# A change to a kernel

A Trainium2 kernel in raw Bass. Each change is traced through the code before it is run; then its result is given, and at the end why.

## The inputs

From the reference program:

~~~python
D_MODEL = 2048
BATCH = 1
SEQ = 256
DEPTH = 1
MLSTM_HEADS = 8
MLSTM_QK_DIM = D_MODEL // 16
MLSTM_V_DIM = D_MODEL // 8
MLSTM_QK_WIDTH = MLSTM_HEADS * MLSTM_QK_DIM
MLSTM_WIDTH = MLSTM_HEADS * MLSTM_V_DIM
CHUNK = 128
CONV_WIDTH = D_MODEL
CONV_K = 3
D_FF = ((8 * D_MODEL // 3 + 255) // 256) * 256
EPS = 1e-6
IN_SIZES = (MLSTM_QK_WIDTH, MLSTM_QK_WIDTH, MLSTM_WIDTH, MLSTM_WIDTH,
            MLSTM_HEADS, MLSTM_HEADS,
            CONV_WIDTH, CONV_WIDTH, CONV_WIDTH,
            D_MODEL, D_MODEL)
IN_WIDTH = sum(IN_SIZES)
kernel_name = "hybrid_mlstm_shortconv_gated_block"
_drawn_inputs = setup_inputs
def setup_inputs(seed: int = 0) -> dict:
    key = jax.random.key(seed)
    ks = jax.random.split(key, 16)
    f32 = jnp.float32
    nrm = lambda k, shape, scale: (jax.random.normal(k, shape, f32) * scale).astype(f32)
    x = jax.random.normal(ks[0], (BATCH, SEQ, D_MODEL), f32)
    norm_mix = 1.0 + nrm(ks[1], (DEPTH, D_MODEL), 0.02)
    w_in = nrm(ks[2], (DEPTH, D_MODEL, IN_WIDTH), D_MODEL ** -0.5)
    b_igate = nrm(ks[3], (DEPTH, MLSTM_HEADS), 0.1)
    b_fgate = (jnp.linspace(3.0, 6.0, MLSTM_HEADS, dtype=f32)[None, :]
               + nrm(ks[4], (DEPTH, MLSTM_HEADS), 0.1))
    conv_w = nrm(ks[5], (DEPTH, CONV_K, CONV_WIDTH), CONV_K ** -0.5)
    mh_norm = 1.0 + nrm(ks[6], (DEPTH, MLSTM_WIDTH), 0.02)
    w_branch_a = nrm(ks[7], (DEPTH, MLSTM_WIDTH, D_MODEL), MLSTM_WIDTH ** -0.5)
    w_branch_b = nrm(ks[8], (DEPTH, CONV_WIDTH, D_MODEL), CONV_WIDTH ** -0.5)
    w_out = nrm(ks[9], (DEPTH, D_MODEL, D_MODEL), D_MODEL ** -0.5)
    norm_ffn = 1.0 + nrm(ks[10], (DEPTH, D_MODEL), 0.02)
    w_gate = nrm(ks[11], (DEPTH, D_MODEL, D_FF), D_MODEL ** -0.5)
    w_up = nrm(ks[12], (DEPTH, D_MODEL, D_FF), D_MODEL ** -0.5)
    w_down = nrm(ks[13], (DEPTH, D_FF, D_MODEL), D_FF ** -0.5)
    norm_final = 1.0 + nrm(ks[14], (D_MODEL,), 0.02)
    return {"x": x, "norm_mix": norm_mix, "w_in": w_in, "b_igate": b_igate, "b_fgate": b_fgate,
            "conv_w": conv_w, "mh_norm": mh_norm, "w_branch_a": w_branch_a,
            "w_branch_b": w_branch_b, "w_out": w_out, "norm_ffn": norm_ffn,
            "w_gate": w_gate, "w_up": w_up, "w_down": w_down, "norm_final": norm_final}
def setup_inputs(seed=0):
    import zlib
    import numpy as np
    out = dict(_drawn_inputs(seed))
    spreads = {}
    factors = {'b_igate': 64.0, 'mh_norm': 8.0, 'norm_ffn': 4.4, 'norm_final': 7.775}
    for name, (base, spread) in spreads.items():
        noise = np.random.default_rng([zlib.crc32(name.encode()), seed]).standard_normal(out[name].shape)
        drawn = base * np.exp(spread * noise) if base else spread * noise
        out[name] = __import__('jax').numpy.asarray(drawn.astype(out[name].dtype))
    for name, factor in factors.items():
        out[name] = (out[name] * factor).astype(out[name].dtype)
    return out
~~~

## The kernel

This version passes the check below. Parts that the changes do not touch are left out, as marked.

~~~python
from contextlib import ExitStack
import numpy as np
import concourse.bass as bass
from concourse import mybir
ALU = mybir.AluOpType
ACT = mybir.ActivationFunctionType
AX = mybir.AxisListType
F32 = mybir.dt.float32
F32R = mybir.dt.float32r
P = 128
COLS = 512
RAW_SLOTS = 4
SPLIT_SLOTS = 2
KB = 4
MASKED = -1e30
EVEN = 112
STEPS = "SsSsSsSs"
PAIR_OF = (0, 2, 1, 3, 4, 6, 5, 7)
LAST_S = 6
PLAIN_OF = (2, 2)
FRONT_S = (((2, 4, 6),) * 3 + ((4, 6),) + ((2, 4, 6),) * 2 + ((4, 6),) * 2 + ((2, 4, 6),) * 4 + ((4, 6),) * 4)
FRONT = 3
FRONT_BANKS = [{n: at + k for at, names in ((p % 2 * 4, ("P2", "Q3", "Q4", "E")),
                                            (4 - p % 2 * 4, ("P1", "P6", "P7", "Q5")))
                for k, n in enumerate(names)} for p in range(len(FRONT_S))]
FORM_STEPS_X = (2, 4, 6)
FIRST_BANKS = ((4, 5), (6, 7))
# ... lines 28 to 34 stand in the diff
    main, other = (0, 4) if odd else (4, 0)
    names = ("P2", "Q5", "Q3", "Q4")
    others = ("P1", "P6", "P7", "FREE")
    return {n: main + k for k, n in enumerate(names)} | {n: other + k for k, n in enumerate(others)}
def starts(turn):
    return isinstance(turn, int) and turn == 0
class Chunk:
    def __init__(self, at, turn=0, stride=0):
        self.at, self.turn, self.stride = at, turn, stride
    def count(self, more):
        return self.at + more + self.turn * self.stride
    def landed(self, other=0):
        return 16 * ((self.at - other) // RAW_SLOTS + 1) + self.turn * (16 * self.stride // RAW_SLOTS)
    def next(self):
        return Chunk(self.at + 1, self.turn, self.stride)
    @property
    def raw(self):
        return self.at % RAW_SLOTS
    @property
    def split(self):
        return self.at % SPLIT_SLOTS
def hybrid_block(nc, x, x_tiles, gains, w_in, w_gates, b_gates, conv_w, w_branch_a, w_branch_b,
                 w_out, w_gate, w_up, w_down, norm_final, out):
    _, SEQ, D = x.shape
    H = b_gates.shape[0]
    DK, DV = D // 16, D // 8
    CHUNK = 128
    RT = SEQ // P
    KC = D // P
    F = w_gate.shape[2]
    FC = F // P
    NB = D // COLS
    FB = F // COLS
# ... lines 68 to 70 left out
    assert RT == 2 and CHUNK == P and DK == P and KC == 16 and NB == 4 and TAPS == 3
# ... lines 72 to 84 left out
    G_DOWN = G_FFN + 2 * FB * BC
# ... lines 86 to 99 left out
    with ExitStack() as ctx:
        BASE = -(-nc.sbuf_base // 64) * 64
        CH = KB * COLS * 4
        AT = KC * SEQ * 4
        RING = BASE
        R1 = RING + (RAW_SLOTS + 2 * SPLIT_SLOTS) * CH
        R2 = R1 + 2 * AT
        R3 = R2 + 2 * AT
        Z = R3 + 2 * AT
        def at(name, shape, dt, offset):
            return nc.alloc_sbuf_tensor_at(name, shape, dt, offset=offset)
# ... lines 111 to 113 left out
        xT_hi, xT_lo = at("xT_hi", [P, KC, SEQ], F32R, R1), at("xT_lo", [P, KC, SEQ], F32R, R1 + AT)
# ... lines 115 to 132 left out
        s = R1
# ... lines 134 to 144 left out
        assert s + 8192 <= R2 + AT and FC * SEQ * 4 == 2 * AT + 12288
# ... lines 146 to 186 left out
        c_cx = [at(f"c_cx{b}", [P, RT, COLS], F32, o) for b, o in enumerate((R2 + 8192, R2 + AT + 12288))]
        nat_of, cb_of = [nat, nat, nat, cb], [cb, cb, cb2, cb3]
        last_tap = at("last_tap", [P, COLS], F32, R3 + 30720)
        taps_of = [taps] * TURNS + [taps[0:2] + [last_tap]] * (NB - TURNS)
        gate_a = [late1, late2, nat, cb2]
        gate_b = [cb, cb3] + [at(f"gate_b{n}", [P, RT, COLS], F32, o) for n, o in ((2, R3 + 12288), (3, R3 + AT + 12288))]
        assert VX + 24576 <= 2 * AT + 12288
        c_pair = [[c_x[:, 0], c_x[:, 1]]] * FRONT + [[t[:] for t in c] for c in (
            (cb2, cb3), (nat, cb), c_cx, (nat, cb2), (cb, cb3), gate_a[0:2], gate_a[2:4], gate_b[0:2], gate_b[2:4])]
        y_t = (at("y_t_hi", [P, 3 * COLS], F32R, R1), at("y_t_lo", [P, 3 * COLS], F32R, R1 + 6144),
               at("y_t_raw", [P, 3, COLS], F32, R1 + 12288))
        y_forms_at = (at("y_form_hi", [P, 2, 4, P], F32R, R1 + 18432), at("y_form_lo", [P, 2, 4, P], F32R, R1 + 22528))
        cu_pick, cu_form_raw = at("cu_pick", [P, 2, 2, SEQ], F32, R1), at("cu_form_raw", [P, 2, 4, P], F32, R1 + 6144)
        hm_pick, hm_form_raw = at("hm_pick", [P, 2, 2, SEQ], F32, Z), at("hm_form_raw", [P, 2, 4, P], F32, Z + 4096)
        c_b = [[at(f"c_b{n}{b}", [P, RT, COLS], F32, o) for b, o in enumerate(offsets)]
               for n, offsets in enumerate(((R3 + AT, R3 + AT + 4096), (Z, Z + VX // 2)))]
        c_a = [at(f"c_a{b}", [P, RT, COLS], F32, R2 + AT + 4096 * b) for b in range(2)]
        y_b = gate_b[0:2] + [at(f"y_b{n}", [P, RT, COLS], F32, R2 + AT + 4096 * n) for n in (2, 3)]
        GATES_AT = FRONT + 3
        GATED = GATES_AT + 6
        c_pair += [[t[:] for t in c] for c in (*c_b, c_a, c_a)]
        t_pair = [(t_hi_x, t_lo_x, t_raw_x)] * FRONT + [late_t] * 9 + [y_t] * 4
        form_pair = [(x_form_hi, x_form_lo)] * FRONT + [late_forms] * 9 + [y_forms_at] * 4
        tile_pair = [(xT_hi, xT_lo)] * GATED + [(cuT_hi, cuT_lo)] * 2 + [(hmT_hi, hmT_lo)] * 2
        mT_hi = at("mT_hi", [P, KC, SEQ], F32R, R2)
        mT_lo = at("mT_lo", [P, 3 * KB, SEQ], F32R, Z)
        mT_lo_end = at("mT_lo_end", [P, KB, SEQ], F32R, R1 + 34 * P * 4)
# ... lines 214 to 228 stand in the diff
        ident = at("ident", [P, P], F32, s)
        causal = at("causal", [P, P], F32, s + 512)
        vecT = at("vecT", [P, 96], F32, s + 1024)
        ones = at("ones", [64, P], F32R, s + 1408)
        cols = at("cols", [P, 6, H], F32, s + 1920)
        head_cols = at("head_cols", [P, 2, 6], F32, s + 2112)
        gate_bias = at("gate_bias", [H, 2], F32, s + 2176)
        half = at("half", [P, 2 * H], F32, s + 2208)
        ss = at("ss", [P, 2 * H], F32, s + 2272)
        rstd = at("rstd", [P, 2 * H], F32, s + 2336)
        ss1 = at("ss1", [P, RT, NB], F32, s + 2400)
        ssx = at("ssx", [P, 2, RT], F32, s + 2432)
        r_x = at("r_x", [P, 2, RT], F32, s + 2464)
        den = at("den", [P, 4], F32, s + 2496)
        sums = at("sums", [P, RT], F32, s + 2528)
        pick = at("pick", [64, H], F32, s + 2560)
        ss_y = at("ss_y", [P, RT, NB + 1], F32, s + 2592)
        assert s + 2632 <= nc.sbuf_usable_end, (s + 2632, nc.sbuf_usable_end)
        A_IN, WK, INT, EMC = 0, 2, 3, 4
        V_MIX, V_MH, V_FN, V_END = 0, KC, 2 * KC, 3 * KC
        ps = ctx.enter_context(nc.psum_tensor("ps", [P, 8, COLS], F32))
        def sem(name):
            return ctx.enter_context(nc.semaphore(name))
        second_landed, second_hi, first_lo = sem("second_landed"), sem("second_hi"), sem("first_lo")
        raw_landed = [sem(f"raw_landed{n}") for n in range(RAW_SLOTS)]
        first_landed, half_hi = [sem(f"first_landed{u}") for u in range(2)], sem("half_hi")
        hi_split, lo_split = sem("hi_split"), sem("lo_split")
        hi_used, lo_used = sem("hi_used"), sem("lo_used")
# ... lines 257 to 260 left out
        x_again, final_landed, stored = sem("x_again"), sem("final_landed"), [sem("stored0"), sem("stored1")]
# ... lines 262 to 290 left out
        down_form_step, down_form_hi_done, down_form_lo_done = (sem("down_form_step"), sem("down_form_hi_done"),
                                                                sem("down_form_lo_done"))
        extra_out = sem("extra_out")
        x_picked, x_form_step, x_form_hi_done, x_form_lo_done = (sem("x_picked"), sem("x_form_step"),
                                                                 sem("x_form_hi_done"), sem("x_form_lo_done"))
        late_form_step, y_form_step = sem("late_form_step"), sem("y_form_step")
        xp1_out, x_extra, x_main = sem("xp1_out"), sem("x_extra"), sem("x_main")
        down_done, y_sum, y_squared, y_total = sem("down_done"), sem("y_sum"), sem("y_squared"), sem("y_total")
        eps_set, y_rstd, y_gained = sem("eps_set"), sem("y_rstd"), sem("y_gained")
        y_left, y_right, stored_left = sem("y_left"), sem("y_right"), sem("stored_left")
        block = ctx.enter_context(nc.Block())
        GRP_HM, GRP_M, GRP_F = 0, NB, 2 * NB
        HI_HM, HI_M = 0, NB * KB
        S_TURNS = STEPS.count("S")
        S_BEFORE = [STEPS[:j].count("S") for j in range(2 * BC)]
        T_STEPS = 3
        FORM_STEPS = (0, 5, 10)
        FIRST_S = STEPS.index("S")
        FORM_AT = (0, 12, 24)
        F_BLOCKS = NB - 1
        FRONT_AT = ((G_QK + 2 * BC, G_V, G_V + 2 * BC) +
                    tuple(G_CONV + 3 * TURNS * BC + 2 * BC * n for n in range(3)) + tuple(G_O + 2 * BC * n for n in range(6)) +
                    tuple(G_Y + 2 * BC * n for n in range(4)))
        PAIRS = len(FRONT_AT)
        T_FRONT = sum(len(s) for s in FRONT_S)
        X_EXTRA = X_MAIN = 4
        def front_turns(p, j):
            return sum(len(s) for s in FRONT_S[:p]) + FRONT_S[p].index(j)
        def front_s_before(p, j):
# ... lines 320 to 338 stand in the diff
        @block.sync
        def _(sp):
            def load(chunk, source, ks=KB):
                if not (isinstance(chunk.turn, int) and chunk.count(0) < RAW_SLOTS):
                    sp.wait_ge(lo_split, chunk.count(1 - RAW_SLOTS))
                dst = w_raw[:, chunk.raw, :]
                if len(source.shape) == 3:
                    dst = dst.rearrange("p (k n) -> p k n", k=ks)
                sp.dma_start(dst, source).then_inc(raw_landed[chunk.raw], 16)
            def load_block(at_chunk, turn, stride, w, col):
                for q in range(BC):
                    load(Chunk(at_chunk + q, turn, stride), w[:, q * KB:(q + 1) * KB, bass.ds(col, COLS)])
            def load_xT(j):
                sp.dma_start(xT_raw[:, 2 * j:2 * j + 2, :], x_tiles[:, 2 * j:2 * j + 2, :]).then_inc(xT_landed[j], 16)
            sp.dma_start(vecT[:, 0:V_END], gains).then_inc(gains_landed, 16)
            load_xT(0)
            sp.dma_start(w_raw[:, 0, CH // 8:CH // 4], w_in_k[:, 1, C_QK:C_QK + 2 * COLS]).then_inc(raw_landed[0], 16)
            for j in range(1, 2 * BC):
                load_xT(j)
                if j == 1:
                    for k in range(2):
                        sp.dma_start(w_raw[:, 1, k * CH // 8:(k + 1) * CH // 8],
                                     w_in_k[:, 2 + k, C_QK:C_QK + 2 * COLS]).then_inc((second_landed, raw_landed[1])[k], 16)
                else:
                    load(Chunk(G_QK + j), w_in_k[:, 2 * j:2 * j + 2, C_QK:C_QK + 2 * COLS], 2)
                if j == RAW_SLOTS - 1:
                    sp.dma_start(wg_raw[:], w_gates).then_inc(wg_landed, 16)
# ... lines 366 to 386 left out
                for n, c in enumerate((C_CB, C_CC, C_CX)):
                    load_block(G_CONV + (3 * i + n) * BC, 0, 0, w_in_k, c + i * COLS)
                load_taps(i)
            for n, c in enumerate((C_CB, C_CC, C_CX)):
                load_x_pair(FRONT + n, c + 2 * COLS)
                if n == 1:
                    load_taps(TURNS)
            for n, c in enumerate((C_O, C_O + 2 * COLS, C_GA, C_GA + 2 * COLS, C_GB, C_GB + 2 * COLS)):
                load_x_pair(GATES_AT + n, c)
            for n, (w, c) in enumerate(((w_b_k, 0), (w_b_k, 2 * COLS), (w_a_k, 0), (w_a_k, 2 * COLS))):
                load_x_pair(GATED + n, c, w)
            load_block(G_OUT, 0, 0, w_out_k, 0)
            load(Chunk(G_OUT + BC), w_out_k[:, 0:KB, COLS:2 * COLS])
            sp.wait_ge(m_done, NB)
            sp.dma_start(x1[:], x_rows).then_inc(x_again, 16)
            for q in range(1, BC):
                load(Chunk(G_OUT + BC + q), w_out_k[:, q * KB:(q + 1) * KB, COLS:2 * COLS])
            with sp.Fori(2, NB) as i:
                load_block(G_OUT, i, BC, w_out_k, i * COLS)
            halves = lambda w: w.rearrange("p (h k) n -> p h k n", h=2)
            raw_units = w_raw[:].rearrange("p s (h u n) -> p s h u n", h=2, u=2)
            def load_pair(i):
                for j in range(2 * BC):
                    c = Chunk(G_FFN + j, i, 2 * BC)
                    sp.wait_ge(lo_split, c.count(1 - RAW_SLOTS))
                    for u, w in ((1, w_gate_k), (0, w_up_k)):
                        sp.dma_start(raw_units[:, c.raw, :, u, :],
# ... lines 414 to 420 stand in the diff
                             w_down_k[:, k:k + 2, col:col + 2 * COLS]).then_inc(raw_landed[chunk.raw], 16)
            with sp.Fori(0, FB) as i:
                load_pair(i)
            for c in range(2 * DN):
                load_down(c)
                if c == DN + 9:
                    sp.wait_ge(lo_used, G_DOWN + DN + 4)
                    sp.dma_start(g_final[:],
                                 norm_final.rearrange("(a n) -> a n", a=1).to_broadcast([P, D])).then_inc(
                                     final_landed, 16)
            for r in range(RT):
                for n in range(NB // 2):
                    c = (NB // 2 + n) * COLS
                    if r == 0:
                        sp.wait_ge(y_left, n + 1)
                        sp.dma_start(out_rows[:, r, n * COLS:(n + 1) * COLS],
                                     y[:, r, n * COLS:(n + 1) * COLS]).then_inc(stored[0], 16)
                    sp.wait_ge(y_right, r * (NB // 2) + n + 1)
                    sp.dma_start(out_rows[:, r, c:c + COLS], y[:, r, c:c + COLS]).then_inc(stored[r], 16)
            sp.wait_ge(stored[0], 16 * NB)
            sp.wait_ge(stored[1], 16 * NB // 2)
            sp.wait_ge(stored_left, 16)
        @block.gpsimd
        def _(pool):
            pool.memset(ident[:], 0.0).then_inc(setup, 1)
            pool.memset(causal[:], 0.0).then_inc(setup, 1)
            pool.wait_ge(setup, 2)
# ... lines 448 to 479 left out
            pool.wait_ge(cols_ready, 1)
            stage(0)
            pool.wait_ge(act_out, A_CONV)
            pool.memset(late1[0:1, 0, :], 0.0).then_inc(late_zero, 1)
            pool.memset(late2[0:2, 0, :], 0.0).then_inc(late_zero, 1)
            with pool.Fori(1, NB) as i:
                stage(i)
            def late_x_forms():
                steps = lambda t: t[:].bitcast(F32).rearrange("p (g k) t -> p g k t", g=4)[:, 1:4, 0:2, :]
                nc.gpsimd.tensor_tensor(out=late_pick[:], in0=steps(xT_hi), in1=steps(xT_lo),
                                        op=ALU.add).then_inc(late_form_step, 1)
                pool.wait_ge(late_form_step, 1)
                for n in range(2):
                    nc.gpsimd.tensor_tensor(out=late_form_raw[:, :, n, :], in0=late_pick[:, :, 0, n * P:(n + 1) * P],
                                            in1=late_pick[:, :, n, P:2 * P] if n else late_pick[:, :, 0, P:2 * P],
                                            op=ALU.subtract).then_inc(late_form_step, 1)
                pool.wait_ge(late_form_step, 3)
                nc.gpsimd.tensor_tensor(out=late_form_raw[:, :, 2, :], in0=late_form_raw[:, :, 1, :],
                                        in1=late_pick[:, :, 0, 0:P], op=ALU.subtract).then_inc(late_form_step, 1)
                pool.wait_ge(late_form_step, 4)
                nc.gpsimd.tensor_tensor(out=late_form_raw[:, :, 3, :], in0=late_form_raw[:, :, 2, :],
                                        in1=late_pick[:, :, 1, 0:P], op=ALU.add).then_inc(late_form_step, 1)
            pool.wait_ge(staged, 2 * NB)
            late_x_forms()
            pool.wait_ge(h_squared, RT * H)
            rstd_of(h_mean, ss[:], ss[:], rstd[:], 1, DV, h_rstd)
# ... lines 506 to 512 stand in the diff
                    pool.wait_ge(act_out_of, 2 * FB - 2)
                if d >= 2:
                    pool.wait_ge(down_form_lo_done, d - 1)
                nc.gpsimd.tensor_tensor(out=raw[:, 0:2, :], in0=actT[:, k, :].rearrange("p (a t) -> p a t", a=2),
                                        in1=actT[:, k:k + 2, P:2 * P], op=ALU.subtract).then_inc(down_form_step, 1)
                pool.wait_ge(down_form_step, 3 * d + 1)
                nc.gpsimd.tensor_tensor(out=raw[:, 2, :], in0=raw[:, 1, :], in1=actT[:, k, 0:P],
                                        op=ALU.subtract).then_inc(down_form_step, 1)
                pool.wait_ge(down_form_step, 3 * d + 2)
                nc.gpsimd.tensor_tensor(out=raw[:, 3, :], in0=raw[:, 2, :], in1=actT[:, k + 1, 0:P],
                                        op=ALU.add).then_inc(down_form_step, 1)
            for d in range(ND):
                down_forms(d)
            for r in range(RT):
                pool.wait_ge(y_total, r + 1)
                nc.gpsimd.tensor_tensor(out=r_x[:, 0, r:r + 1], in0=sums[:, r:r + 1], in1=half[:, 0:1],
                                        op=ALU.pow).then_inc(y_rstd, 1)
        @block.scalar
        def _(act):
            copy = lambda o, i, **kw: nc.scalar.activation(o, i, ACT.Copy, **kw)
            def split(chunk, landed=None):
                if landed is None:
                    act.wait_ge(raw_landed[chunk.raw], chunk.landed(2 * FB * BC if chunk.at >= G_DOWN else 0))
                else:
                    act.wait_ge(*landed)
                if not (isinstance(chunk.turn, int) and chunk.count(0) < SPLIT_SLOTS):
# ... lines 539 to 784 left out
            def pair_split(j, i):
# ... lines 786 to 789 left out
                before = T_FRONT + S_BEFORE[j] + i * S_TURNS
# ... lines 791 to 797 left out
            def first_split(i):
                before = T_FRONT + S_BEFORE[FIRST_S] + i * S_TURNS
# ... lines 800 to 849 left out
                banks = pair_banks(odd)
                for j in range(2 * BC):
                    if j == LAST_S + 1:
                        if not last:
                            first_split(i + 1)
                        act.wait_ge(lo_used, Chunk(G_FFN + LAST_S, i, 2 * BC).count(1))
                        if not first:
                            act.wait_ge(dve_out, V_FFN + i)
                        if first:
                            act.wait_ge(x1_rstd, 1)
                        copy(c_gate[:, 0, :], ps[:, banks["P1"], :]).then_inc(p1_out, 1)
                    if j < 2 * BC - 1:
                        pair_split(j + 1, i)
                    elif last:
                        split(Chunk(G_DOWN))
                        stage(0)
                    else:
                        pair_split(FIRST_S, i + 1)
                    if not first and j == 0:
                        silu(i - 1, 0)
                        silu(i - 1, 1)
                    if not first and j in (5, 6):
                        act_taken(i - 1, j - 5, banks["FREE"])
                    if first and j in (1, 2):
                        f_high(NB - 1, NB, 2, j - 1)
                    if first and j == 2:
                        forms_high(1, form_raw1, FORM_AT[1], FORM_AT[2] - FORM_AT[1])
# ... lines 877 to 890 stand in the diff
                    act.wait_ge(t_step, turns * T_STEPS + T_STEPS)
                    act.wait_ge(lo_used, s_chunk_before(c).count(1))
                    copy(t_hi[:], t_raw[:].rearrange("p u n -> p (u n)")).then_inc(t_hi_done, 1)
                split(chunk)
                stage(c)
            def squares(r, n, at_sum):
                act.wait_ge(y_sum, at_sum)
                nc.scalar.activation(sq_y[:, n % 2], x1[:, r, n * COLS:(n + 1) * COLS], ACT.Square,
                                     scale=float(D) ** -0.5, accum_out=ss_y[:, r, n:n + 1]).then_inc(y_squared, 1)
            def scaled(r, n):
                part = y[:, r, n * COLS:(n + 1) * COLS]
                copy(part, part, scale=r_x[:, 0, r:r + 1]).then_inc(y_left, 1)
            ffn_turn(0, False)
            with act.Fori(0, FB // 2 - 1) as i:
                ffn_turn(i * 2 + 1, True)
                ffn_turn(i * 2 + 2, False)
            ffn_turn(FB - 2, True)
            ffn_turn(FB - 1, False, last=True)
            for c in range(2 * DN):
                g, s = c // DN, c % DN
                if c + 1 < 2 * DN:
                    down_split(c + 1)
                if s == D_LAST + 1:
                    act.wait_ge(lo_used, down_chunk(c).count(0))
                    if g > 0:
                        act.wait_ge(extra_out, g * EXTRA_STEPS)
                    copy(c_gate[:, 0, :], ps[:, DOWN_BANKS[g]["P1"], :]).then_inc(p1_out, 1)
                if c == 0:
                    for r in range(RT):
                        silu(FB - 1, r)
                if c == 2:
                    for h in range(2):
                        act_taken(FB - 1, h, DOWN_BANKS[0][("P7", "Q5")[h]])
                if g == 1 and s in (10, 11):
                    r = s - 10
                    if r == 0:
                        act.wait_ge(lo_used, down_chunk(c).count(0))
# ... lines 928 to 947 left out
        def _(dve):
# ... lines 949 to 1157 left out
            def head_step(step):
# ... lines 1159 to 1173 left out
                STEPS = 7
# ... lines 1175 to 1346 left out
            def pair_split(j, i):
# ... lines 1348 to 1351 left out
                before = T_FRONT + S_BEFORE[j] + i * S_TURNS
# ... lines 1353 to 1359 left out
            def weight_sums(j, i):
                c = Chunk(G_FFN + j, i, 2 * BC)
                before = T_FRONT + S_BEFORE[j] + i * S_TURNS
# ... lines 1363 to 1366 left out
            def down_sums(c):
                chunk = down_chunk(c)
                dve.wait_ge(raw_landed[chunk.raw], chunk.landed(2 * FB * BC))
# ... lines 1370 to 1378 left out
            def forms(g, raw, plain):
                a, b = f_raw[g], f_raw[g + 2]
                sums = KB - plain
                at_s, at_p = slice(0, sums), slice(sums, KB)
                s1, s2, s4 = (raw[:, KB + plain + k * sums:KB + plain + (k + 1) * sums, :] for k in range(3))
                top, low = slice(0, P), slice(P, 2 * P)
                if sums:
                    V.tensor_tensor(s1, a[:, at_s, low], b[:, at_s, low], ALU.subtract).then_inc(form_step, 1)
                V.tensor_tensor(raw[:, 0:KB, :], a[:, :, top], a[:, :, low], ALU.subtract).then_inc(form_step, 1)
                if sums:
                    dve.wait_ge(form_step, FORM_STEPS[g] + 1)
                    V.tensor_tensor(s2, s1, a[:, at_s, top], ALU.subtract).then_inc(form_step, 1)
                V.tensor_tensor(raw[:, KB:KB + plain, :], b[:, at_p, top], b[:, at_p, low],
                                ALU.subtract).then_inc(form_step, 1)
                if sums:
                    dve.wait_ge(form_step, FORM_STEPS[g] + 3)
                    V.tensor_tensor(s4, s2, b[:, at_s, top], ALU.add).then_inc(form_step, 1)
# ... lines 1396 to 1403 left out
            for n in range(NB):
                for q in range(BC):
# ... lines 1406 to 1419 left out
                    if n == NB - 1 and q == 1:
                        forms(0, form_raw0, PLAIN_OF[0])
# ... lines 1422 to 1436 left out
            def ffn_turn(i, odd, last=False):
                first = starts(i)
                banks = pair_banks(odd)
                for j in range(2 * BC):
# ... lines 1441 to 1455 left out
                    if first and j == 2:
                        f_low(NB - 1, NB, 2, 1)
                        forms(1, form_raw1, PLAIN_OF[1])
# ... lines 1459 to 1463 left out
                        pair_split(j + 1, i)
                    elif last:
                        stage(0)
                        split(Chunk(G_DOWN))
                    if first and j == 0:
                        dve.wait_ge(x1_squared, RT * NB)
                        V.tensor_reduce(sums[:], ss1[:], axis=AX.X, op=ALU.add).then_inc(x1_summed, 1)
                    if first and j == 1:
                        f_low(NB - 1, NB, 2, 0)
                    if not first and j == 3:
                        swiglu(i - 1)
                def add(n, out, name, in1, op):
                    if n < 4:
                        dve.wait_ge(bank_done, i * 3 + n)
                    else:
                        dve.wait_ge(lo_used, Chunk(G_FFN + 2 * BC - 1, i, 2 * BC).count(1))
                    V.tensor_tensor(out, ps[:, banks[name], :], in1, op).then_inc(c_step, 1)
                add(1, c_gate[:, 0, :], "P2", c_gate[:, 0, :], ALU.add)
                if not last:
                    pair_split(FIRST_S, i + 1)
                dve.wait_ge(u_step, i * 2 + 2)
                add(2, c_up[:, 0, :], "Q5", c_up[:, 0, :], ALU.subtract)
                add(2, c_up[:, 1, :], "Q5", c_gate[:, 1, :], ALU.subtract)
                dve.wait_ge(c_step, i * 5 + 2)
                add(3, c_up[:, 0, :], "Q3", c_up[:, 0, :], ALU.add)
                add(4, c_gate[:, 1, :], "Q4", c_gate[:, 1, :], ALU.add)
            def stage(c):
# ... lines 1491 to 1504 stand in the diff
                    dve.wait_ge(t_hi_done, down_turns(c) + 1)
                    V.tensor_tensor(t_lo[:], t_raw[:].rearrange("p u n -> p (u n)"), t_hi[:].bitcast(F32),
                                    ALU.subtract).then_inc(t_lo_done, 1)
                split(down_chunk(c))
            block_of = lambda t, r, n: t[:, r, n * COLS:(n + 1) * COLS]
            def take_extra(g, part):
                banks = DOWN_BANKS[g]
                first, second = 2 * g, 2 * g + 1
                done = g * EXTRA_STEPS
                bank = lambda name: ps[:, banks[name], :]
                if part == 0:
                    dve.wait_ge(lo_used, down_chunk(g * DN + D_LAST).count(1))
                    dve.wait_ge(act_turned, 2 * FB)
                    for r in range(RT):
                        V.tensor_tensor(block_of(x1, r, first), bank("Q5"), block_of(x1, r, first),
                                        ALU.add).then_inc(extra_out, 1)
                elif part == 1:
                    dve.wait_ge(p1_out, FB + g + 1)
                    V.tensor_tensor(c_up[:, 0, :], bank("P6"), c_gate[:, 0, :], ALU.add).then_inc(extra_out, 1)
                    dve.wait_ge(extra_out, done + 3)
                    V.tensor_tensor(c_gate[:, 1, :], bank("P7"), c_up[:, 0, :], ALU.add).then_inc(extra_out, 1)
                else:
                    dve.wait_ge(extra_out, done + 4)
                    V.tensor_tensor(block_of(x1, 0, second), block_of(x1, 0, second), c_gate[:, 0, :],
                                    ALU.add).then_inc(extra_out, 1)
                    V.tensor_tensor(block_of(x1, 0, first), block_of(x1, 0, first), c_up[:, 0, :],
# ... lines 1531 to 1541 left out
            with dve.Fori(0, FB // 2 - 1) as i:
                ffn_turn(i * 2 + 1, True)
                ffn_turn(i * 2 + 2, False)
            ffn_turn(FB - 2, True)
            ffn_turn(FB - 1, False, last=True)
            for c in range(2 * DN):
                g, s = c // DN, c % DN
                if is_down_s(c + 2):
                    down_sums(c + 2)
                if c + 1 < 2 * DN:
                    down_split(c + 1)
                if c == 0:
                    swiglu(FB - 1)
                if D_LAST < s <= D_LAST + 3:
                    take_extra(g, s - D_LAST - 1)
                if c == DN:
                    dve.wait_ge(lo_used, down_chunk(c).count(0))
# ... lines 1559 to 1561 left out
                if g == 1 and s in (14, 17):
                    r = (14, 17).index(s)
# ... lines 1564 to 1591 left out
        def _(pe):
# ... lines 1593 to 1636 left out
            E_SUMS = (("P1", "A11", 1), ("P6", "S2", 0), ("P7", "D1", 5), ("P2", "A12", 3), ("Q5", "S1", 4),
                      ("Q3", "S4", 2), ("Q4", "A22", 6))
            E_PLAIN = (("P2", "A11", 1), ("P2", "A12", 3), ("Q3", "A11", 0), ("Q3", "A12", 2),
                       ("Q4", "A21", 1), ("Q4", "A22", 3), ("E", "A21", 0), ("E", "A22", 2))
            EXTRA = ("P1", "P6", "P7", "Q5")
            def front_step(p, j):
# ... lines 1643 to 1645 left out
                def tile(part, name):
# ... lines 1647 to 1649 left out
                    n = ("D1", "S1", "S2", "S4").index(name)
                    return form_pair[p][part][:, FORM_STEPS_X.index(j) - (p >= GATED), n, :]
# ... lines 1652 to 1659 left out
                begun = set()
                for name, t, u in parts:
                    begins = name not in begun and j == (s_steps[0] if name in EXTRA else 0)
                    begun.add(name)
# ... lines 1664 to 1667 left out
                for n, (name, t, u) in enumerate(parts):
                    ends = (j == (s_steps[-1] if name in EXTRA else 2 * BC - 1) and
# ... lines 1670 to 1878 left out
            def tile_of(part, c, name):
                f, form = ((fT_hi, form_hi), (fT_lo, form_lo))[part]
# ... lines 1881 to 1887 left out
                n = FORM_AT[g] + {"D1": k, "D2": KB + p_at, "S1": KB + plain + s_at,
                                  "S2": KB + plain + sums + s_at, "S4": KB + plain + 2 * sums + s_at}[name]
                return form[:, n, :] if n < FORMS else (more_hi, more_lo)[part][:, n - FORMS, :]
            SUMS = (("P1", "A11", 1), ("P6", "S2", 0), ("P7", "D1", 5), ("P2", "A12", 3), ("Q5", "S1", 4),
                    ("Q3", "S4", 2), ("Q4", "A22", 6))
            PLAIN = (("P2", "A11", 1), ("P2", "A12", 3), ("Q5", "A21", 0), ("Q5", "A22", 2),
                     ("Q3", "D1", 0), ("Q3", "D2", 2), ("Q4", "A21", 1), ("Q4", "A22", 3))
            def first_step(c, parts, extra, high, low, i, turns):
# ... lines 1896 to 1898 left out
                for part in own:
                    high(part)
                pe.wait_ge(t_hi_done, turns)
                for part in of_sums:
                    high(part)
# ... lines 1904 to 1909 left out
                for part, added in zip(late, (1, 3, 4)):
# ... lines 1911 to 1914 left out
                    last = high(part)
# ... lines 1916 to 1919 left out
            def pair_step(j, i, odd):
# ... lines 1921 to 1930 left out
                def high(part):
                    name, tile, u = part
                    T.matmul(ps[:, banks[name], :], tile_of(0, k, tile), moving(0, u),
                             start=begins(name) and part is own(name)[0], stop=False)
                    return T.matmul(ps[:, banks[name], :], tile_of(1, k, tile), moving(0, u), start=False, stop=False)
# ... lines 1936 to 1940 left out
                turns = T_FRONT + S_BEFORE[j] + i * S_TURNS + 1
                if j == FIRST_S:
                    first_step(c, parts, extra, high, low, i, turns)
# ... lines 1944 to 1946 left out
                if j == 2 * BC - 1:
                    pe.wait_ge(lo_split, c.count(1))
                    for name in dict.fromkeys(p[0] for p in parts):
                        for part in own(name):
                            last = high(part)
# ... lines 1952 to 1957 left out
                for part in parts:
                    last = high(part)
# ... lines 1960 to 1965 left out
                first = starts(i)
                free = pair_banks(odd)["FREE"]
                for j in range(2 * BC):
                    if first and j == 0:
                        pe.wait_ge(dve_out, V_FFN - 1)
                        pe.wait_ge(f_lo_done, F_BLOCKS)
                        pe.wait_ge(form_lo_done, 1)
                    if first and j == KB:
                        pe.wait_ge(f_lo_done, F_BLOCKS + 2)
                        pe.wait_ge(form_lo_done, 2)
                    if not first and j == 0:
                        pe.wait_ge(u_step, i * 2)
                    pair_step(j, i, odd)
                    if first and j in (0, 1):
                        pe.wait_ge(dve_out, V_FFN)
                        pe.wait_ge(f_raw_done, F_BLOCKS + j)
                        turn_half(x1[:, :, (NB - 1) * COLS:NB * COLS], j, free, f_turned)
                    if not first and j in (4, 5):
                        turn_act(i - 1, j - 4, free)
            ffn_turn(0, False)
            with pe.Fori(0, FB // 2) as i:
                ffn_turn(i * 2 + 1, True)
                ffn_turn(i * 2 + 2, False)
            def down_operands(c):
                chunk = down_chunk(c)
                banks = DOWN_BANKS[c // DN]
                def tile(part, name):
# ... lines 1993 to 2000 stand in the diff
                    return (t_hi, t_lo)[half][:, (u - 4) * COLS:(u - 3) * COLS]
                def high(part, start=False):
                    name, t, u = part
                    T.matmul(ps[:, banks[name], :], tile(0, t), moving(0, u), start=start, stop=False)
                    return T.matmul(ps[:, banks[name], :], tile(1, t), moving(0, u), start=False, stop=False)
                def low(part, stop=False):
                    name, t, u = part
                    return T.matmul(ps[:, banks[name], :], tile(0, t), moving(1, u), start=False, stop=stop)
                return high, low
            def down(c):
                g, s = c // DN, c % DN
                chunk = down_chunk(c)
                high, low = down_operands(c)
                parts = E_SUMS if is_down_s(c) else E_PLAIN
# ... lines 2015 to 2026 stand in the diff
                for n, part in enumerate(parts):
                    name = part[0]
                    ends = s == (D_LAST if name in EXTRA else DN - 1)
                    last = low(part, ends and name not in [p[0] for p in parts[n + 1:]])
                last.then_inc(lo_used, 1)
            for c in range(2 * DN - 2):
# ... lines 2033 to 2043 stand in the diff
                    pe.wait_ge(dve_out, V_FFN + FB)
                    for h in range(2):
                        turn_half(c_up, h, DOWN_BANKS[0][("P7", "Q5")[h]], act_turned)
            for r in range(RT):
                own = E_PLAIN[4 * r:4 * r + 4]
                for c in (2 * DN - 2, 2 * DN - 1):
                    chunk = down_chunk(c)
                    high, low = down_operands(c)
                    if r == 0:
                        pe.wait_ge(hi_split, chunk.count(1))
                        pe.wait_ge(a_lo_staged, c + 1)
                    if c < 2 * DN - 1:
                        for part in own:
                            high(part)
                        if r == 0:
                            pe.wait_ge(lo_split, chunk.count(1))
                        for part in own:
                            low(part)
                        continue
                    for b in range(2):
                        for part in own[2 * b:2 * b + 2]:
                            high(part)
                        if r == 0 and b == 0:
                            pe.wait_ge(lo_split, chunk.count(1))
                        low(own[2 * b])
                        low(own[2 * b + 1], stop=True).then_inc(down_done, 1)
_INS = ["x", "x_tiles", "gains", "w_in", "w_gates", "b_gates", "conv_w", "w_branch_a", "w_branch_b",
# ... lines 2071 to 2095 left out
~~~

## The check

Each version is built for the chip and then run in the instruction-level simulator with its race detector on. The run must end, and the outputs must be finite and agree with the reference within bounds. A version can fail by a data race, a semaphore race, a deadlock, NaN or inf, wrong values, a read of memory that it has not written, or a refusal by the build. The simulator fills memory that was never written with NaN and refuses most reads of bytes that still belong to an earlier tile.

## Change 1, to the kernel above

~~~diff
--- before.py
+++ after.py
@@ -28,7 +28,8 @@
 CONV_BANKS = (4, 6, 0)
 TURNS = 2
 HEAD_STEPS = 6
-DOWN_S = (3, 6, 8, 11, 13, 16, 18)
+DOWN_S = ((3, 6, 9, 12, 15, 18), (3, 5, 7, 9, 11, 13, 15, 18))
+DOWN_FORMS = DOWN_S[0] + (20, 21)
 DOWN_BANKS = [{n: at + k for at, names in ((4 * g, ("P2", "Q3", "Q4", "E")), (4 - 4 * g, ("P1", "P6", "P7", "Q5")))
                for k, n in enumerate(names)} for g in range(2)]
 def pair_banks(odd):
@@ -214,15 +215,15 @@
         sq_x1 = at("sq_x1", [P, COLS], F32, LATE + AT)
         form_raw1 = at("form_raw1", [P, 12, P], F32, LATE)
         a_hi, a_lo = at("a_hi", [P, 2, 2, SEQ], F32R, LATE_F), at("a_lo", [P, 2, 2, SEQ], F32R, LATE_F + AT)
-        ND = len(DOWN_S)
+        ND = len(DOWN_FORMS)
         down_form_hi, down_form_lo = ([at(f"down_form_{n}{d}", [P, 4, P], F32R, LATE_F + h * AT + 4096 + 2048 * d if d < 6
-                                          else R1 + 4096 + 2048 * h) for d in range(ND)]
+                                          else R1 + 4096 * (d - 5) + 2048 * h) for d in range(ND)]
                                       for h, n in enumerate(["hi", "lo"]))
         down_form_raw = at("down_form_raw", [P, 2, 4, P], F32, R1)
-        assert ND <= 7
+        assert len(DOWN_S[1]) == ND == 8
         g_final = at("g_final", [P, D], F32, LATE)
         y = at("y", [P, RT, D], F32, LATE + D * 4)
-        sq_y = at("sq_y", [P, 2, COLS], F32, R1)
+        sq_y = at("sq_y", [P, 2, COLS], F32, R1 + 12288)
         CONST = Z + 2 * AT + 12288
         assert s + 2 * 1056 <= CONST, (s, CONST)
         s = CONST
@@ -320,19 +321,26 @@
             d = FRONT_S[p].index(j)
             return Chunk(FRONT_AT[p] + FRONT_S[p][d - 1] if d else FRONT_AT[p - 1] + FRONT_S[p - 1][-1])
         DN = FC // 2
-        D_LAST = DOWN_S[-1]
+        D_LAST = DOWN_S[0][-1]
+        rest = [[k for k in range(DN) if k not in forms] for forms in (DOWN_S[0], DOWN_FORMS)]
+        DOWN_K = [[DOWN_FORMS[at_s.index(s)] if s in at_s else left.pop(0) for s in range(DN)]
+                  for at_s, left in zip(DOWN_S, rest)]
         EXTRA_STEPS, MAIN_STEPS = 8, 4
         def down_chunk(c):
             return Chunk(G_DOWN + c)
         def is_down_s(c):
-            return c < 2 * DN and c % DN in DOWN_S
+            return c < 2 * DN and c % DN in DOWN_S[c // DN]
+        def down_form(c):
+            return DOWN_S[c // DN].index(c % DN)
+        def forms_new(c):
+            return c < DN or down_form(c) >= len(DOWN_S[0])
         def down_turns(c):
-            return T_FRONT + S_TURNS * FB + c // DN * ND + DOWN_S.index(c % DN)
+            return T_FRONT + S_TURNS * FB + c // DN * len(DOWN_S[0]) + down_form(c)
         def s_chunk_before(c):
-            if c == DOWN_S[0]:
+            if c == DOWN_S[0][0]:
                 return Chunk(G_FFN + LAST_S, FB - 1, 2 * BC)
-            d = DOWN_S.index(c % DN)
-            return down_chunk(c // DN * DN + DOWN_S[d - 1] if d else DN * (c // DN - 1) + D_LAST)
+            d = down_form(c)
+            return down_chunk(c // DN * DN + DOWN_S[c // DN][d - 1] if d else DN * (c // DN - 1) + D_LAST)
         def units(half):
             w = w_hi if half == 0 else w_lo
             return w[:].rearrange("p s (u n) -> p s u n", u=4)
@@ -414,7 +422,7 @@
                                      halves(w)[:, :, PAIR_OF[j], bass.ds(i * COLS, COLS)]).then_inc(
                                          pair_landed[c.raw], 16)
             def load_down(c):
-                k, col = c % DN * 2, c // DN * 2 * COLS
+                k, col = 2 * DOWN_K[c // DN][c % DN], c // DN * 2 * COLS
                 chunk = down_chunk(c)
                 sp.wait_ge(lo_split, chunk.count(1 - RAW_SLOTS))
                 sp.dma_start(w_raw[:, chunk.raw, :].rearrange("p (k n) -> p k n", k=2),
@@ -506,7 +514,7 @@
             pool.wait_ge(x1_summed, 1)
             rstd_of(x1_mean, sums[:], sums[:], r_x[:, 1, :], 1, D, x1_rstd)
             def down_forms(d):
-                k = 2 * DOWN_S[d]
+                k = 2 * DOWN_FORMS[d]
                 raw = down_form_raw[:, d % 2]
                 if d == 0:
                     pool.wait_ge(lo_used, G_DOWN)
@@ -877,14 +885,14 @@
             def stage(c):
                 if c >= 2:
                     act.wait_ge(lo_used, down_chunk(c).count(-1))
-                k = c % DN * 2
+                k = 2 * DOWN_K[c // DN][c % DN]
                 copy(a_hi[:, c % 2], actT[:, k:k + 2, :]).then_inc(a_hi_staged, 1)
             def down_split(c):
                 chunk = down_chunk(c)
                 if is_down_s(c):
                     turns = down_turns(c)
-                    if c < DN:
-                        d = DOWN_S.index(c)
+                    if forms_new(c):
+                        d = down_form(c)
                         act.wait_ge(down_form_step, 3 * (d + 1))
                         copy(down_form_hi[d][:], down_form_raw[:, d % 2]).then_inc(
                             down_form_hi_done, 1)
@@ -1491,14 +1499,14 @@
                 dve.wait_ge(a_hi_staged, c + 1)
                 if c >= 2:
                     dve.wait_ge(lo_used, down_chunk(c).count(-1))
-                k = c % DN * 2
+                k = 2 * DOWN_K[c // DN][c % DN]
                 V.tensor_tensor(a_lo[:, c % 2], actT[:, k:k + 2, :], a_hi[:, c % 2].bitcast(F32),
                                 ALU.subtract).then_inc(a_lo_staged, 1)
             def down_split(c):
                 stage(c)
                 if is_down_s(c):
-                    if c < DN:
-                        d = DOWN_S.index(c)
+                    if forms_new(c):
+                        d = down_form(c)
                         dve.wait_ge(down_form_hi_done, d + 1)
                         V.tensor_tensor(down_form_lo[d][:], down_form_raw[:, d % 2], down_form_hi[d][:].bitcast(F32),
                                         ALU.subtract).then_inc(down_form_lo_done, 1)
@@ -1993,8 +2001,7 @@
                     if name[0] == "A":
                         r = int(name[1]) - 1
                         return (a_hi, a_lo)[part][:, c % 2, int(name[2]) - 1, r * P:(r + 1) * P]
-                    form = (down_form_hi, down_form_lo)[part][DOWN_S.index(c % DN)]
-                    return form[:, ("D1", "S1", "S2", "S4").index(name), :]
+                    return (down_form_hi, down_form_lo)[part][down_form(c)][:, ("D1", "S1", "S2", "S4").index(name), :]
                 def moving(half, u):
                     if u < 4:
                         return units(half)[:, chunk.split, u, :]
@@ -2015,12 +2022,12 @@
                 pe.wait_ge(hi_split, chunk.count(1))
                 pe.wait_ge(a_lo_staged, c + 1)
                 if is_down_s(c):
-                    pe.wait_ge(down_form_lo_done, DOWN_S.index(s) + 1)
+                    pe.wait_ge(down_form_lo_done, down_form(c) + 1)
                     pe.wait_ge(t_hi_done, down_turns(c) + 1)
                 begun = set()
                 for part in parts:
                     name = part[0]
-                    last = high(part, start=name not in begun and s == (DOWN_S[0] if name in EXTRA else 0))
+                    last = high(part, start=name not in begun and s == (DOWN_S[g][0] if name in EXTRA else 0))
                     begun.add(name)
                 last.then_inc(hi_used, 1)
                 pe.wait_ge(lo_split, chunk.count(1))
@@ -2033,11 +2040,11 @@
                 if c == 0:
                     pe.wait_ge(u_step, 2 * FB)
                     pe.wait_ge(act_out_of, 2 * FB - 2)
-                if c == DOWN_S[0]:
+                if c == DOWN_S[0][0]:
                     pe.wait_ge(act_out_of, 2 * FB)
                 if c == DN:
                     pe.wait_ge(extra_out, 4)
-                if c == DN + DOWN_S[0]:
+                if c == DN + DOWN_S[1][0]:
                     pe.wait_ge(y_sum, MAIN_STEPS)
                 down(c)
                 if c == 1:
~~~

### Trace

1. Hunks in order.
 - `DOWN_S` becomes two tuples, and `DOWN_FORMS` is new.
 - Form tiles: `ND`, one more hi/lo pair in R1, and `sq_y` moved to R1+12288.
 - Helpers: `D_LAST`, `DOWN_K`, `is_down_s`, `down_form`, `forms_new`, `down_turns`, `s_chunk_before`.
 - `load_down`: which `w_down` rows land in `w_raw`.
 - GpSimd `down_forms`: which `actT` rows it reads.
 - ScalarE and VectorE `stage` and `down_split`: `actT` rows, form copies, `down_form_hi_done` and `down_form_lo_done`.
 - TensorE: form operand, `down_form_lo_done` wait, start flag, and two waits keyed on the first S step.

2. Constants. D_FF = 5632, so FC = 44, DN = 22, FB = 11. `DOWN_S[0]` has 6 entries and `DOWN_S[1]` has 8. `DOWN_FORMS` = (3,6,9,12,15,18,20,21), so ND = 8 and the assert holds. `D_LAST` = 18 is the last step of both tuples, so `s == D_LAST` still closes the EXTRA banks in both halves. Both start at 3.

3. Is `DOWN_K` a permutation? For g=0, S steps map to themselves and `left.pop(0)` yields the others in order, so it is the identity. For g=1, steps 3,5,7,9,11,13,15,18 take 3,6,9,12,15,18,20,21. The remaining 14 steps (0,1,2,4,6,8,10,12,14,16,17,19,20,21) take 0,1,2,4,5,7,8,10,11,13,14,16,17,19. That is 14 values for 14 places, each k once. `load_down`, ScalarE `stage` and VectorE `stage` all use `2 * DOWN_K[...]`, so weights and activations pair up. At c=27 (s=5), `down_form` = 1 and form 1 was built from k = 2*6, while `DOWN_K[1][5]` = 6. They agree.

4. Turn counts. `down_turns` gives offsets 0..5 for g=0 and 6+0..6+7 for g=1, which is consecutive and 14 in all. `s_chunk_before(25)`: d=0, so `DN * 0 + 18`, the last S chunk of the first half. For c=27 it is chunk 25. Both name the previous user of `t_hi`/`t_lo`.

5. Does a run of S steps two apart deadlock on the single `t_raw`/`t_hi`/`t_lo`? Take c=29.
 - VectorE iteration 27 issues `down_sums(29)` before `down_split(28)`. Its `t_lo` for 27 was issued in iteration 26, after `t_hi_done`, so ScalarE has already read `t_raw` for 27.
 - ScalarE iteration 28 runs `down_split(29)`, waiting for `t_step` and `lo_used` of chunk 27.
 - TensorE chunk 27 needs only splits and stages up to 27, issued earlier on both engines.
 - `stage(29)` itself waits for chunk 27.
 No cycle appears. Lines 1370 to 1378, the body of `down_sums`, are left out; nothing about them is assumed.

6. GpSimd form steps. Each form adds 3 to `down_form_step`. Form 6 waits `down_form_lo_done >= 5` and form 7 waits for 6. Those come from forms 4 and 5 at c=15 and c=18, in the first half, so forms 6 and 7 are produced long before c=37 and c=40. `forms_new(37)` is true (d=6), so ScalarE waits 21 and VectorE waits `down_form_hi_done >= 7`. `forms_new(25)` is false. hi_done and lo_done therefore reach exactly 8, in order.

7. Are `actT` rows 40 to 43 written before GpSimd reads them? The d==0 wait is only `act_out_of, 2 * FB - 2`, which covers rows 0 to 39. Forms 6 and 7 read k = 40 and 42, from the last block. This looks like a race. Form 6, however, waits for lo_done 5, which VectorE raises at c=15 after `stage(15)` has waited `lo_used >= G_DOWN + 14`. Chunk 13 on TensorE comes after `if c == DOWN_S[0][0]: pe.wait_ge(act_out_of, 2 * FB)`. That chain of semaphore waits puts both halves of the last block before form 6, and form 7 follows it. Ordered.

8. `down_form_raw` slots. Form 6 overwrites slot 0 after form 4's lo subtraction, and that subtraction itself waited for the hi copy. Form 7 does likewise with slot 1. Both then stay live until c=37 and c=40. That is why the old `sq_y` at R1 would clash with them.

9. Bytes in R1. Raw takes 0 to 4096. Form 6 takes 4096 to 8192 (hi, then lo). Form 7 takes 8192 to 12288. `sq_y`, 2*512*4 = 4096, takes 12288 to 16384. No overlap among them. Forms 0 to 5 end at offset 4096 + 12288 = AT, inside each `LATE_F` half. Who else holds R1+8192 to 16384 then? `y_t`, `cu_pick` and similar belong to the earlier pair phase. Lines 134 to 144 and 146 to 186 are left out, so other holders cannot be listed; `mT_lo_end` at 34 tiles into R1 fits a run of FFN form tiles below it. New writes there follow `lo_used, G_DOWN`, after every FFN chunk.

10. Does the permuted reading in g=1 meet a later overwrite? `g_final` lands at LATE once chunk DN+3 is used, and `y` follows at LATE+8192. The `actT` address is in left-out lines; if LATE is its base, `g_final` covers rows 0 to 7 and `y` rows 8 to 23. Rows 0 to 7 are k 0 to 3, still read at s=0..3. The left half of `y` covers k 4,5 (steps 4,6) and k 8,9 (steps 10,9). The right half covers k 6,7 (5,8) and k 10,11 (12,14). The steps after 14 read k 13,14,21,16,17,19 (and k 20 at 15), all above row 23. The guard of chunk DN+3 still suffices, and the printed hooks for the row work sit at s = 14 and 17. No harm even in that case.

11. TensorE. `start` for EXTRA uses `DOWN_S[g][0]` = 3. The waits at c=3 and c=25 stay on the same steps as before (3 and DN+3). Non-EXTRA banks start at s=0, where steps are plain. The tail chunks 42 and 43 are plain and use the staged slots c%2. The split of sums and plain steps over a bank does not alter the total, since each S step's seven products replace the same eight terms.

12. `down_form` is called only where `is_down_s` holds, so `.index` cannot raise. `is_down_s(44)` stops at `c < 2 * DN` before indexing `DOWN_S[2]`.

13. Weighing. No fault was found. The riskiest new access is GpSimd's read of `actT` rows 40 to 43, closed by `pool.wait_ge(down_form_lo_done, d - 1)` through VectorE's `lo_used` wait to TensorE's `act_out_of, 2 * FB`. The residual risk is an unprinted tenant of R1+8192 to 16384. The forecast is a pass.

Verdict before the run: it passes the check (chance of passing: 86 in 100).

### Result

The version passed the check. It also gave the right result on a Trainium2 chip.

## Why change 1 passed

A near version failed with a data race:

~~~text
RaceCondition: Single-core race (core 0)
WRITE(g_final_178) without proper synchronization with prior op READ(actT_68) which is Pool instruction #66, but this WRITE is only synchronized with Pool instructions through #65. The current op is SDMA packets on HWDGE queue of SP (qSPDynamicHW) engines 0,1,2,3,4,5,6,7,8,9,10,11,12,13,14,15 (#411 on engine 0).
Prior Instruction I-922 :  PL TensorTensor wait:S[down_form_lo_done]>=5 out=[dt.float32@down_form_raw_177_set:[[1024, 128], [1, 256]]] in=[dt.float32@actT_68_set+512:[[11264, 128], [1, 256]], dt.float32@actT_68_set+640:[[11264, 128], [256, 2], [1, 128]]] op=AluOpType.subtract  update:S[down_form_step]++1
[cut]
~~~

From that version to this one:

~~~diff
--- before.py
+++ after.py
@@ -30,5 +30,5 @@
 HEAD_STEPS = 6
 DOWN_S = ((3, 6, 9, 12, 15, 18), (3, 5, 7, 9, 11, 13, 15, 18))
-DOWN_FORMS = DOWN_S[0] + (1, 4)
+DOWN_FORMS = DOWN_S[0] + (20, 21)
 DOWN_BANKS = [{n: at + k for at, names in ((4 * g, ("P2", "Q3", "Q4", "E")), (4 - 4 * g, ("P1", "P6", "P7", "Q5")))
                for k, n in enumerate(names)} for g in range(2)]
~~~

The weakest place is GpSimd's early reading of `actT` for the two forms that only the second half uses. `k = 2 * DOWN_FORMS[d]` picks the rows. With `(20, 21)`, forms 6 and 7 read rows 40 to 43.

In the near version, with `(1, 4)`, form 6 read rows 2 and 3. The message shows this: `actT_68_set+512` is row 2 at 256 elements a row, and the wait is `down_form_lo_done>=5`. `g_final`, [P, 2048], is loaded over those bytes after `sp.wait_ge(lo_used, G_DOWN + DN + 4)`.

By chunk DN+3 TensorE has waited `down_form_lo_done` up to 6, which orders GpSimd through form 5. That is consistent with "only synchronized with Pool instructions through #65". Form 6 is first consumed at chunk 37, too late to order the load.

The deciding rule comes from the message: a write must be ordered after the prior read of the same bytes. The change does not add that order; its rows lie clear of the write. `g_final` spans eight rows' worth of bytes, and with `y` after it 24. The base of `actT` is not printed, but the race puts `g_final` on row 2 or 3, so its eight rows' worth of bytes end by row 11 and `y` ends by row 27: rows 40 to 43 lie beyond both. Forms 0 to 5 are consumed in the first half, which protects their reads.

The trace in hindsight. The forecast was right. Step 10 came nearest: it weighed `g_final` and `y` against the second half's steps, but did not test GpSimd's early form reads, where the near version raced. Step 13 named the right read, rows 40 to 43, yet closed it only against its writers, not against the later `g_final` write.

Step 10 is false at "k 8,9 (steps 10,9)": `DOWN_FORMS[2]` is 9 at s=7, so k 9 is read at step 7; step 9 reads k 12. The conclusion stands. The same step puts the printed hooks for the row work at s = 14 and 17 and leaves out ScalarE's printed one, `if g == 1 and s in (10, 11):`.

Steps 9 and 10 rested on left-out addresses. The near message confirms that `g_final` overlaps `actT`, at row 2 or 3 at least. The pass settles, for the simulator, the doubt about R1+8192 to 16384 and the left-out `down_sums` body.

To carry over. When operands are prepared early for a later use, check the preparing engine's source rows against every later overwrite of that buffer as well as against their writers. A guard on the consumer's progress orders only those preparations the consumer has already waited for.
